# A change to a kernel

A Trainium2 kernel in Tile for eight cores. Each change is traced through the code before it is run; then its result is given, and at the end why.

## The inputs

From the reference program:

~~~python
D_MODEL = 2048
BATCH = 1
SEQ = 512
DEPTH = 1
CTX_LEN = 256
GRID_W = 64
D_MIX = D_MODEL
W_CONV = D_MIX // 2
W_LRU = D_MIX - W_CONV
N_CONV_GROUPS = 16
N_LRU_HEADS = 16
LRU_HEAD_DIM = W_LRU // N_LRU_HEADS
CONV_A_WIDTH = 3
CONV_A_LEFT = 1
CONV_B_WIDTH = 4
CONV_B_LEFT = 2
LRU_C = 8.0
N_DIR = 2
D_IN_PROJ = 4 * W_CONV + 2 * W_LRU
EPS = 1e-6
kernel_name = "hybrid_conv_rglru_parallel_heads_dit"
_drawn_inputs = setup_float32
def setup_float32(seed: int = 0) -> dict:
    key = jax.random.key(0)
    ks = jax.random.split(key, 20)
    f = jnp.float32
    nrm = lambda k, s, sc: jax.random.normal(k, s, f) * sc
    a0 = jax.random.uniform(ks[17], (DEPTH, N_DIR, W_LRU), f, 0.9, 0.999)
    s = a0 ** (1.0 / LRU_C)
    lru_lambda = jnp.log(s) - jnp.log1p(-s)
    return {
        "x": nrm(ks[0], (BATCH, SEQ, D_MODEL), 1.0),
        "c": nrm(ks[1], (BATCH, D_MODEL), 1.0),
        "ctx": nrm(ks[2], (BATCH, CTX_LEN, D_MODEL), 1.0),
        "c_ctx": nrm(ks[3], (D_MODEL,), 1.0),
        "norm_g": 1.0 + nrm(ks[4], (DEPTH, D_MODEL), 0.02),
        "w_ada": nrm(ks[5], (DEPTH, D_MODEL, 3 * D_MODEL), 0.5 * D_MODEL ** -0.5),
        "b_ada": nrm(ks[6], (DEPTH, 3 * D_MODEL), 0.02),
        "w_in": nrm(ks[7], (DEPTH, D_MODEL, D_IN_PROJ), D_MODEL ** -0.5),
        "w_conv_a": nrm(ks[8], (DEPTH, CONV_A_WIDTH, W_CONV), CONV_A_WIDTH ** -0.5),
        "w_conv_b": nrm(ks[9], (DEPTH, CONV_B_WIDTH, W_LRU), CONV_B_WIDTH ** -0.5),
        "b_conv_b": nrm(ks[10], (DEPTH, W_LRU), 0.02),
        "lru_wa": nrm(ks[11], (DEPTH, N_DIR, N_LRU_HEADS, LRU_HEAD_DIM, LRU_HEAD_DIM), LRU_HEAD_DIM ** -0.5),
        "lru_ba": nrm(ks[12], (DEPTH, N_DIR, W_LRU), 0.02),
        "lru_wx": nrm(ks[13], (DEPTH, N_DIR, N_LRU_HEADS, LRU_HEAD_DIM, LRU_HEAD_DIM), LRU_HEAD_DIM ** -0.5),
        "lru_bx": nrm(ks[14], (DEPTH, N_DIR, W_LRU), 0.02),
        "lru_lambda": lru_lambda,
        "w_out": nrm(ks[15], (DEPTH, D_MIX, D_MODEL), D_MIX ** -0.5),
        "final_g": 1.0 + nrm(ks[16], (D_MODEL,), 0.02),
    }
def setup_float32(seed=0):
    import zlib
    import numpy as np
    out = dict(_drawn_inputs(seed))
    spreads = {}
    factors = {'norm_g': 5.216,
     'lru_ba': 200.0,
     'lru_bx': 200.0,
     'final_g': 22.976,
     'ctx': 48.584,
     'c_ctx': 64.0,
     'b_conv_b': 64.0,
     'lru_lambda': 24.328,
     'w_conv_b': 7.345,
     'lru_wa': 8.0,
     'lru_wx': 8.0}
    for name, (base, spread) in spreads.items():
        noise = np.random.default_rng([zlib.crc32(name.encode()), seed]).standard_normal(out[name].shape)
        drawn = base * np.exp(spread * noise) if base else spread * noise
        out[name] = __import__('jax').numpy.asarray(drawn.astype(out[name].dtype))
    for name, factor in factors.items():
        out[name] = (out[name] * factor).astype(out[name].dtype)
    return out
def setup_inputs():
    return {k: jnp.asarray(v).astype(jnp.bfloat16) for k, v in setup_float32(0).items()}
~~~

## The kernel

This version passes the check below. Lines that stand in the diff are not repeated here, as marked.

~~~python
import concourse.bass as bass
from concourse import mybir
from concourse.libnrt import CoreAddress, get_dma_mask_from_physical, logical_to_physical_core_id
from concourse.masks import make_identity
from concourse.replica_groups import get_cc_xor_peer_info
BF = mybir.dt.bfloat16
F32 = mybir.dt.float32
ACT = mybir.ActivationFunctionType
ALU = mybir.AluOpType
ALL = ("core_a", "core_b", "hbm")
COLS = ("hbm", "core_a", "core_b")
GROUPS = [list(range(8))]
EPS = 1e-6
POOL = [mybir.EngineType.Pool]
def input_shard_spec():
    return {
        "x": (None, None, "hbm"),
        "ctx": (None, None, "hbm"),
        "norm_g": (None, COLS),
        "w_in": (None, "hbm", None),
        "w_conv_a": (None, None, ALL),
        "w_conv_b": (None, None, ALL),
        "b_conv_b": (None, ALL),
        "lru_wa": (None, None, ALL, None, None),
        "lru_wx": (None, None, ALL, None, None),
        "lru_ba": (None, None, ALL),
        "lru_bx": (None, None, ALL),
        "lru_lambda": (None, None, ALL),
        "w_out": (None, None, COLS),
        "final_g": (COLS,),
    }
def physical(arm, rank):
    return logical_to_physical_core_id(arm.logical - arm.logical % 8 + rank, arm.node_id_4)
def kernel(tc, ins, outs):
    nc = tc.nc
    out = outs[0]
    with (
        tc.sbuf_pool(name="sb", bufs=1) as sb,
        tc.psum_pool(name="ps", bufs=1) as ps,
        tc.manual_schedule(),
    ):
        V, A, G, T = nc.vector, nc.scalar, nc.gpsimd, nc.tensor
        dma = nc.sync.dma_start
        def after(inst, other):
            tc.add_manual_dep(
                inst.ins, other.ins.name, mybir.DependencyInfo(mybir.DependencyClass.Sync, mybir.DependencyReason.DATA), reason="pace the loads"
            )
            return inst
        xt = [sb.tile([128, 1024], BF, name=f"xt{i}") for i in range(6)]
        crow = sb.tile([128, 2, 16], BF, name="crow")
        def xload(i):
            src = ins["x"][0, 128 * i : 128 * i + 128, :] if i < 4 else ins["ctx"][0, 128 * i - 512 : 128 * i - 384, :]
            return dma(out=xt[i][:], in_=src)
        wssf = sb.tile([128, 16, 2, 129], F32, name="wss")
        wss = wssf[:].bitcast(BF)
        rfinf = wssf[:].rearrange("p k s c -> p (k s) c")
        rfin = rfinf.bitcast(BF)
        rss = sb.tile([128, 6], F32, name="rss")
        allS = sb.tile([128, 8, 4], F32, name="allS")
        allH = sb.tile([128, 8, 4], F32, name="allH")
        rv_ = {s: sb.tile([128, 512], BF, name=f"rv{s}") for s in range(6)}
        rvc = sb.tile([128, 256], BF, name="rvc")
        rbias = sb.tile([128, 2], F32, name="rbias")
        yall = [sb.tile([128, 8, 512], BF, name="yall0"), sb.tile([128, 8, 512], BF, name="yall1")]
        G.memset(wssf[:, :, 0, 128:129], 0.0)
# ... lines 66 to 71 stand in the diff
        dma(out=prow[2:50, :], in_=ins["b_ada"][0, :].rearrange("(j p) -> j p", p=128))
        prow2 = sb.tile([12, 128], BF, name="prow2")
        adav = ins["w_ada"][0, :, :].rearrange("(p k) c -> p k c", k=16)
# ... lines 75 to 86 stand in the diff
        def winload(s, k0=0, k1=8):
            return dma(out=win[s][:, k0:k1, :], in_=wv[:, k0:k1, bass.ds(jS * 256 + 1024 * s, 256)])
        winload(4, 0, 4)
        dma(out=prow2[0:2, :], in_=ins["lru_ba"][0])
        dma(out=prow2[2:4, :], in_=ins["lru_bx"][0])
# ... lines 92 to 104 stand in the diff
            sems=20,
        ) as cc:
            def pair_send(dst, src, sem):
                for arm in tc.SwitchCoreId(POOL, n=128):
                    peer = get_cc_xor_peer_info(arm.logical, 1, node_id_4=arm.node_id_4)
                    cc.remote_dma(dst, src, remote_sem=cc.sems[sem], pid=peer.peer_pid, routing_id=peer.peer_routing_id, dma_engine_mask=peer.peer_dma_mask)
                cc.wait_inc(cc.sems[sem], 16, acquire=[dst])
            def allgather(dst, src, sem):
                inc = cc.remote_dma_broadcast_einops(dst, src, remote_sem=cc.sems[sem], repeat="R p f -> S p R f")
                cc.wait_inc(cc.sems[sem], inc, acquire=[dst])
            ident = sb.tile([128, 128], BF, name="ident")
            make_identity(nc, ident[:])
            G.dma_start(out=prow[0:2, :], in_=ins["norm_g"][0, :].rearrange("(j p) -> j p", p=128))
            ones = sb.tile([128, 128], BF, name="ones")
            G.memset(ones[:], 1.0)
            eps = sb.tile([128, 1], F32, name="eps")
            G.memset(eps[:], EPS)
            mhalf = sb.tile([128, 6], F32, name="mhalf")
            G.memset(mhalf[:], -0.5)
            wbd = sb.tile([128, 2, 2, 128], BF, name="wbd")
            G.memset(wbd[:], 0.0)
            vl = sb.tile([128, 8, 67], BF, name="vl")
            vc = sb.tile([128, 259], BF, name="vc")
            G.memset(vl[:], 0.0)
            G.memset(vc[:], 0.0)
            tmask = sb.tile([12, 64], BF, name="tmask")
            G.memset(tmask[:], 1.0)
            for base, cm, st_ in ((-9, 1, 1), (72, -1, -1), (-7, 1, 0), (10, -1, 0)):
# ... lines 133 to 146 stand in the diff
                V.tensor_add(rs[:, lo:hi], ss[:, lo:hi], rss[:, lo:hi])
                V.tensor_scalar(rs[:, lo:hi], rs[:, lo:hi], 1.0 / 2048, EPS, op0=ALU.mult, op1=ALU.add)
                G.tensor_tensor(rs[:, lo:hi], rs[:, lo:hi], mhalf[:, lo:hi], op=ALU.pow)
            def bank(name, tag="B"):
                return ps.tile([128, 512], F32, name=name, tag=tag, bufs=4)
            warm = bank("warm")
            def spin(n):
                for _ in range(n):
                    T.matmul(warm[:].rearrange("p (a b) -> p a b", a=4), ident[:], ident[:].unsqueeze(1).broadcast_to([128, 4, 128]), start=True, stop=True)
            th = sb.tile([128, 2, 16], F32, name="th")
            sc2 = sb.tile([128, 16, 2], BF, name="sc2")
            ch = sb.tile([128, 2, 16], F32, name="ch")
            prm = sb.tile([128, 2], F32, name="prm")
            bad = sb.tile([128, 3, 2], F32, name="bad")
            b1 = sb.tile([128, 2], F32, name="b1")
# ... lines 162 to 169 stand in the diff
            def ada(w, pa):
                for j in range(2):
                    for k in range(16):
                        last = T.matmul(pa[:, j, :], w[:, k, 128 * j : 128 * j + 128], sc2[:, k, :], start=(k == 0), stop=(k == 15))
                return last
# ... lines 175 to 212 stand in the diff
            hb = sb.tile([128, 4], F32, name="hb")
            wah = sb.tile([128, 3], F32, name="wah")
            dgb = sb.tile([128, 4, 128], BF, name="dgb")
# ... lines 216 to 222 stand in the diff
            half = lambda t: t[:].rearrange("p (j h) f -> p j h f", h=2)[:, :, bass.ds(halfV, 1), :].rearrange("p j h f -> p j (h f)")
            V.tensor_copy(sown[:], half(allS))
            sq3 = sumsq(3)
            pair_send(rss[:, 0:4], ss[:, 0:4], 0)
            scl = lambda t, k, v: t[:, k // 2, (k % 2) * 2 + v : (k % 2) * 2 + v + 1]
            hT = sb.tile([128, 8, 512], BF, name="hT")
            hT2 = sb.tile([128, 8, 512], BF, name="hT2")
            hTc = sb.tile([128, 8, 256], BF, name="hTc")
            for k in range(8):
                if k < 6:
# ... lines 233 to 242 stand in the diff
            def fold(p, src, n=512):
                T.matmul(p[:, 0:n], ident[:], src, start=False, stop=True)
            def proj(s, off, x=None, last=True, **kw):
                p = bank(f"p{s}")
                pmm(p, s, off, hT2 if x is None else x, 0, 512, last, **kw)
                return p
            sn = {s: sb.tile([128, 512], BF, name=f"sn{s}") for s in range(6)}
            snc = sb.tile([128, 256], BF, name="snc")
            r8 = lambda ap: ap.rearrange("p (a b) -> p a b", a=8)
            after(dma(out=wss[:, 0:8, 0, 0:256], in_=adav[:, 0:8, bass.ds(colS, 256)]), sq3)
            dma(out=wss[:, 8:16, 0, 0:256], in_=adav[:, 8:16, bass.ds(colS, 256)])
            w5 = winload(5)
# ... lines 255 to 263 stand in the diff
                G.tensor_scalar(dgb[:, j, :], ident[:], wb(j), None, op0=ALU.mult)
            ev4 = A.activation(sn[4][:], pvp[:], ACT.Identity)
            pair_send(rss[:, 4:6], ss[:, 4:6], 1)
            pair_send(rv_[4][:], sn[4][:], 2)
            dR = sb.tile([128, 6, 128], BF, name="dR")
            for i in range(4):
                V.tensor_scalar_mul(dR[:, i, :], ident[:], rs[:, i : i + 1])
            tpc = [ps.tile([128, 4, 256], BF, name=f"tpc{m}", tag="A", bufs=4) for m in range(2)]
            for i in range(2):
                for k in range(8):
                    T.transpose(tpc[k // 4][:, k % 4, 128 * i : 128 * i + 128], xt[4 + i][:, 128 * k : 128 * k + 128], ident[:])
            pvo = bank("pvo")
            pmm(pvo, 4, own, hT, 0, 512, last=False, ks=(0, 1, 2, 3))
            pR = bank("pR", "A")
            T.matmul(pR[:], ones[:], dR[:, 0:4, :].rearrange("p a b -> p (a b)"), start=True, stop=True)
            pmm(pvo, 4, own, hT, 0, 512, last=False, ks=(4, 5, 6, 7), first=False)
            Rb = sb.tile([128, 768], BF, name="Rb")
            for k in range(4):
                V.tensor_scalar_mul(hTc[:, k, :], tpc[0][:, k, :], scl(sown, k, 1))
                A.activation(hTc[:, 4 + k, :], tpc[1][:, k, :], ACT.Identity, scale=scl(sown, 4 + k, 1))
                if k == 1:
                    A.activation(Rb[:, 0:512], pR[:], ACT.Identity)
            for k in range(4):
                V.tensor_mul(hT2[:, k, :], hT[:, k, :], Rb[:, 0:512])
                if k == 1:
                    rstd(4, 6)
            pah = ps.tile([128, 2, 2], F32, name="pah", tag="A", bufs=4)
            ada(wss[:, :, 0, :], pah)
# ... lines 292 to 298 stand in the diff
                V.tensor_scalar_mul(dR[:, i, :], ident[:], rs[:, i : i + 1])
            pcx = bank("pcx", "A")
            pmm(pcx, 4, oth, hTc, 0, 256)
            A.activation(snc[:], pcx[:, 0:256], ACT.Identity)
# ... lines 303 to 314 stand in the diff
            def shift(k):
                if k >= 4:
                    A.activation(hT2[:, k, :], hT2[:, k, :], ACT.Identity, bias=scl(shown, k, 0))
                else:
                    V.tensor_scalar(hT2[:, k, :], hT2[:, k, :], scl(shown, k, 0), None, op0=ALU.add)
            pbias = ps.tile([128, 2, 2], F32, name="pbias", tag="A", bufs=4)
            for m in range(2):
# ... lines 322 to 363 stand in the diff
            winload(0)
# ... lines 365 to 371 stand in the diff
            av = [sb.tile([128, 768], F32, name=f"av{d}") for d in range(2)]
            tau = [sb.tile([128, 768], F32, name=f"tau{d}") for d in range(2)]
            st = [sb.tile([128, 768], BF, name=f"st{d}") for d in range(2)]
# ... lines 375 to 400 stand in the diff
            yb = sb.tile([128, 512], BF, name="yb")
# ... lines 402 to 420 stand in the diff
                for k in range(16):
                    T.matmul(pgc[:, j : j + 1], wgt[:, k, 128 * j : 128 * j + 128], sc2[:, k, 0:1], start=(k == 0), stop=(k == 15))
            V.tensor_add(gcol[:], pgc[:], bad[:, 2, :])
            for j in range(2):
                V.tensor_scalar_mul(dg[:, j, :], ident[:], gcol[:, j : j + 1])
            pgo = proj(3, own)
            pgr = ps.tile([128, 256], F32, name="pgr", tag="A", bufs=4)
            T.matmul(pgr[:], ones[:], dg[:].rearrange("p a b -> p (a b)"), start=True, stop=True)
# ... lines 429 to 493 stand in the diff
                    addr = CoreAddress.from_physical(dst)
                    slot = (me % 2) * 4 + me // 2
                    cc.remote_dma(
                        rfinf[:, 8 * i + slot, :],
                        osbf[:, i, :],
                        remote_sem=cc.sems[15 + i],
                        pid=addr.pnc,
                        routing_id=addr.rid,
                        dma_engine_mask=get_dma_mask_from_physical(physical(arm, me), dst),
                    )
                    if me == 0:
                        total = sum(bin(get_dma_mask_from_physical(physical(arm, r), dst)).count("1") for r in range(8))
                        cc.wait_inc(cc.sems[15 + i], total, acquire=[rfinf[:, 8 * i : 8 * i + 8, :]])
            def finish(i, between=None):
                V.tensor_reduce(
# ... lines 509 to 520 stand in the diff
            ship(0)
            out_a(1)
            ship(1)
            out_b(2)
            out_a(2)
# ... lines 526 to 531 stand in the diff
~~~

## The check

Each version is built for the chip and then run in the instruction-level simulator with its race detector on. The run must end, and the outputs must be finite and agree with the reference within bounds. A version can fail by a data race, a semaphore race, a deadlock, NaN or inf, wrong values, a read of memory that it has not written, or a refusal by the build. The simulator fills memory that was never written with NaN and refuses most reads of bytes that still belong to an earlier tile. Tile gives a tile its slot at its first write; tiles of one tag take their slots in the order in which the code first writes them, while other ready work may be reordered; a deadlock over slots is found when the kernel is built. The race detector takes semaphore waits and drains, with what follows from them, as order. Queue order serves between TensorE's matmuls and transposes, except in the row-tile case below; on another engine it does not order a compute instruction's write after an earlier compute instruction's read, whatever the distance. It also counts as data races, when nothing orders them, two engines on one PSUM bank and 32-partition quadrant, reads included; two matmuls from different row tiles of one tiling mode into one bank and quadrant; and two Pool instructions in which different Q7 cores both read or both write the same 16 partitions, the cores being counted from each operand's start partition. A wait on an engine's compute instruction covers its earlier compute instructions. Most reads of SBUF or PSUM bytes last written under another tensor's name are refused, padding included.

## Change 1, to the kernel above

~~~diff
--- before.py
+++ after.py
@@ -66,6 +66,7 @@
         prow = sb.tile([50, 128], BF, name="prow")
         lam = sb.tile([2, 128], BF, name="lam")
         xload(0)
+        xload(1)
         dma(out=crow[:, 0, :], in_=ins["c"][0, :].rearrange("(p k) -> p k", k=16))
         dma(out=crow[:, 1, :], in_=ins["c_ctx"][:].rearrange("(p k) -> p k", k=16))
         dma(out=lam[:], in_=ins["lru_lambda"][0])
@@ -75,12 +76,12 @@
         wgt = sb.tile([128, 16, 256], BF, name="wsc", tag="wgt")
         pidA = A.partition_id()
         colA = (pidA % 2) * 1024 + (pidA // 2) * 256
-        for h in range(2):
-            A.dma_start(out=wgt[:, 8 * h : 8 * h + 8, :], in_=adav[:, 8 * h : 8 * h + 8, bass.ds(colA + 2048, 256)])
+        for k0, k1 in ((0, 8), (8, 16)):
+            A.dma_start(out=wgt[:, k0:k1, :], in_=adav[:, k0:k1, bass.ds(colA + 2048, 256)])
         pid = nc.sync.partition_id()
         jS = pid // 2
         colS = (pid % 2) * 1024 + jS * 256
-        for i in range(1, 4):
+        for i in range(2, 4):
             xload(i)
         win = [sb.tile([128, 8, 256], BF, name=f"win{s}", tag=f"win{s}") for s in range(6)]
         wv = ins["w_in"][0, :, :].rearrange("(k p) c -> p k c", p=128)
@@ -92,13 +93,14 @@
         dma(out=prow2[4:7, :], in_=ins["w_conv_a"][0])
         dma(out=prow2[7:11, :], in_=ins["w_conv_b"][0])
         dma(out=prow2[11:12, :], in_=ins["b_conv_b"][:, :])
+        pidV = V.partition_id()
+        halfV = pidV % 2
+        colV = halfV * 8 + (pidV // 2) * 2
+        colX = (pidV // 2) * 256
         pidT = T.partition_id()
         own = (pidT % 2) * 128
         oth = 128 - own
         colT = (pidT // 2) * 256
-        pidV = V.partition_id()
-        halfV = pidV % 2
-        colV = halfV * 8 + (pidV // 2) * 2
         with tc.collective(
             replica_groups=GROUPS,
             shared_outs=[t[:] for t in (rss, allS, allH, rvc, rbias, *yall, *rv_.values(), wssf)],
@@ -133,14 +135,13 @@
                 G.affine_select(out=tmask[:], in_=tmask[:], pattern=[[st_, 64]], compare_op=ALU.is_ge, fill=0.0, base=base, channel_multiplier=cm)
             cu = sb.tile([128, 8, 66], BF, name="cu")
             G.memset(cu[:], 0.0)
-            G.memset(wssf[:, :, 1, :], 0.0)
             junk = sb.tile([128, 1], F32, name="junk")
             sqa = sb.tile([128, 1024], BF, name="sqa")
             sqv = sb.tile([128, 1024], BF, name="sqv")
             ss = sb.tile([128, 6], F32, name="ss")
             rs = sb.tile([128, 6], F32, name="rs")
             def sumsq(i):
-                if i != 1 and i != 5:
+                if i not in (0, 1, 5):
                     return A.activation(sqa[:], xt[i][:], ACT.Square, accum_out=ss[:, i : i + 1])
                 return V.scalar_tensor_tensor(sqv[:], xt[i][:], 1.0, xt[i][:], op0=ALU.mult, op1=ALU.mult, accum_out=ss[:, i : i + 1])
             def rstd(lo, hi):
@@ -162,8 +163,9 @@
             sp = sb.tile([128, 2], F32, name="sp")
             m4 = sb.tile([128, 2], F32, name="m4")
             p2 = sb.tile([128, 2], F32, name="p2")
-            plam = ps.tile([128, 2], BF, name="plam", tag="B", bufs=4)
-            ppr = ps.tile([128, 50], BF, name="ppr", tag="B", bufs=4)
+            b1p = sb.tile([128, 2], F32, name="b1p")
+            ppl = ps.tile([128, 52], BF, name="ppl", tag="B", bufs=4)
+            ppr, plam = ppl[:, 0:50], ppl[:, 50:52]
             tpk = [ps.tile([128, 2, 512], BF, name=f"tpk{m}", tag="A", bufs=4) for m in range(4)]
             ms = sb.tile([128, 2, 2], F32, name="ms")
             msh = sb.tile([128, 2, 2], F32, name="msh")
@@ -175,38 +177,38 @@
             def xtrans(i):
                 for k in range(8):
                     T.transpose(tpk[k // 2][:, k % 2, 128 * i : 128 * i + 128], xt[i][:, 128 * k : 128 * k + 128], ident[:])
-            spin(5)
-            T.transpose(plam[:], lam[:], ident[0:2, 0:2])
-            spin(6)
-            T.transpose(ppr[:], prow[:], ident[0:50, 0:50])
+            pa = [ps.tile([128, 2], F32, name=f"pa{j}", tag="B", bufs=4) for j in range(2)]
+            spin(3)
+            T.transpose(plam, lam[:], ident[0:2, 0:2])
+            xtrans(0)
+            spin(1)
+            xtrans(1)
             A.activation(junk[:], eps[:], ACT.Softplus)
-            A.activation(sp[:], plam[:], ACT.Softplus, scale=-1.0)
+            A.activation(sp[:], plam, ACT.Softplus, scale=-1.0)
             A.activation(th[:], crow[:], ACT.Tanh, scale=0.5)
+            sumsq(0)
             V.tensor_scalar(ch[:], crow[:], 0.5, None, op0=ALU.mult)
             V.tensor_scalar_mul(m4[:], sp[:], -4.0)
             V.tensor_scalar_mul(p2[:], sp[:], 2.0)
+            T.transpose(ppr, prow[:], ident[0:50, 0:50])
             for v in range(2):
                 V.scalar_tensor_tensor(sc2[:, :, v], th[:, v, :], 1.0, ch[:, v, :], op0=ALU.add, op1=ALU.mult)
-            sumsq(0)
-            xtrans(0)
             V.tensor_copy(prm[:], ppr[:, 0:2])
             V.tensor_copy(bad[:], ppr[:, 2:50].rearrange("p (s q) -> p s q", s=3)[:, :, bass.ds(colV, 2)])
             V.tensor_scalar_add(b1[:], bad[:, 1, :], 1.0)
-            pa = ps.tile([128, 2, 2], F32, name="pas", tag="B", bufs=4)
-            lastpa = ada(wgt, pa)
-            spin(2)
-            for j in range(2):
-                V.tensor_scalar(ms[:, j, :], pa[:, j, :], b1[:, j : j + 1], prm[:, j : j + 1], op0=ALU.add, op1=ALU.mult)
+            V.tensor_mul(b1p[:], b1[:], prm[:])
+            for k in range(16):
+                for j in range(2):
+                    lastpa = T.matmul(pa[j][:], wgt[:, k, 128 * j : 128 * j + 128], sc2[:, k, :], start=(k == 0), stop=(k == 15))
+            A.activation(ms[:, 1, :], pa[1][:], ACT.Identity, scale=prm[:, 1:2], bias=b1p[:, 1:2])
+            V.tensor_scalar(ms[:, 0, :], pa[0][:], b1[:, 0:1], prm[:, 0:1], op0=ALU.add, op1=ALU.mult)
             allgather(allS[:], ms[:].rearrange("p a b -> p (a b)"), 10)
             after(winload(4, 4, 8), lastpa)
             xload(4)
             xload(5)
-            for i in range(1, 4):
+            sumsq(1)
+            for i in range(2, 4):
                 xtrans(i)
-            ppr2 = ps.tile([128, 12], BF, name="ppr2", tag="B", bufs=4)
-            T.transpose(ppr2[:], prow2[:], ident[0:12, 0:12])
-            pwt = ps.tile([128, 64], F32, name="pwt", tag="B", bufs=4)
-            T.matmul(pwt[:], prow2[:], tmask[:], start=True, stop=True)
             prq = sb.tile([128, 12], F32, name="prq")
             wt = sb.tile([128, 64], F32, name="wt")
             wtl = sb.tile([128, 2, 64], F32, name="wtl")
@@ -216,7 +218,6 @@
             dga = sb.tile([128, 3, 128], BF, name="dga")
             wb = lambda j: prq[:, 7 + j : 8 + j]
             bcv = prq[:, 11:12]
-            sumsq(1)
             sumsq(2)
             sown = sb.tile([128, 4, 4], F32, name="sown")
             shown = sb.tile([128, 4, 4], F32, name="shown")
@@ -233,10 +234,6 @@
                     V.tensor_scalar_mul(hT[:, k, :], tpk[k // 2][:, k % 2, :], scl(sown, k, 0))
                 else:
                     A.activation(hT[:, k, :], tpk[k // 2][:, k % 2, :], ACT.Identity, scale=scl(sown, k, 0))
-            V.tensor_copy(prq[:], ppr2[:])
-            V.tensor_copy(wt[:], pwt[:])
-            V.tensor_scalar_mul(hb[:], prq[:, 0:4], 0.5)
-            V.tensor_scalar_mul(wah[:], prq[:, 4:7], 0.5)
             def pmm(p, s, off, x, lo, n, last=True, ks=(0, 1, 2, 3, 4, 5, 6, 7), first=True):
                 for k in ks:
                     T.matmul(p[:, 0:n], win[s][:, k, bass.ds(off, 128)], x[:, k, lo : lo + n], start=(first and k == ks[0]), stop=(k == ks[-1] and last))
@@ -255,9 +252,16 @@
             for h in range(2):
                 for w, nm in enumerate(("lru_wa", "lru_wx")):
                     dma(out=wbd[64 * h : 64 * h + 64, :, w, 64 * h : 64 * h + 64], in_=ins[nm][0, :, h].rearrange("d i j -> i d j"))
-            spin(2)
             pvp = proj(4, oth, hT, ks=(0, 1, 2, 3, 6, 4, 7, 5))
+            ppr2 = ps.tile([128, 12], BF, name="ppr2", tag="B", bufs=4)
+            T.transpose(ppr2[:], prow2[:], ident[0:12, 0:12])
+            pwt = ps.tile([128, 64], F32, name="pwt", tag="B", bufs=4)
+            T.matmul(pwt[:], prow2[:], tmask[:], start=True, stop=True)
             rstd(0, 4)
+            V.tensor_copy(prq[:], ppr2[:])
+            V.tensor_copy(wt[:], pwt[:])
+            V.tensor_scalar_mul(hb[:], prq[:, 0:4], 0.5)
+            V.tensor_scalar_mul(wah[:], prq[:, 4:7], 0.5)
             sumsq(4)
             after(w5, sumsq(5))
             for j in range(4):
@@ -292,7 +296,6 @@
             for j in range(2):
                 lastmod = V.tensor_scalar(msh[:, j, :], pah[:, j, :], bad[:, 0, j : j + 1], None, op0=ALU.add)
             allgather(allH[:], msh[:].rearrange("p a b -> p (a b)"), 11)
-            after(winload(3), lastmod)
             G.tensor_mul(hT2[:, 7, :], hT[:, 7, :], Rb[:, 0:512])
             fold(pvo, rv_[4][:])
             for i in (4, 5):
@@ -303,12 +306,10 @@
             pair_send(rvc[:], snc[:], 5)
             pcv = bank("pcv", "A")
             pmm(pcv, 4, own, hTc, 0, 256)
-            V.tensor_tensor(vl[:, :, 2:66], r8(pvo[:]), r8(Rb[:, 0:512]), op=ALU.mult)
-            for k in (4, 5, 6):
+            for k in (4, 5):
                 V.tensor_mul(hT2[:, k, :], hT[:, k, :], Rb[:, 0:512])
             pRc = bank("pRc", "A")
             T.matmul(pRc[:, 0:256], ones[:], dR[:, 4:6, :].rearrange("p a b -> p (a b)"), start=True, stop=True)
-            A.activation(Rb[:, 512:768], pRc[:, 0:256], ACT.Identity)
             V.tensor_copy(shown[:], half(allH))
             shb = sb.tile([128, 8, 2], BF, name="shb")
             V.tensor_copy(shb[:].rearrange("p a v -> p (a v)"), shown[:].rearrange("p a b -> p (a b)"))
@@ -322,42 +323,63 @@
                 for k in range(8):
                     T.matmul(pbias[:, m, :], win[4][:, k, 128 * m : 128 * m + 128], shb[:, k, :], start=(k == 0), stop=(k == 7))
             bsb = sb.tile([128, 2, 2], F32, name="bsb")
-            for k in (0, 4, 1, 5, 2, 6, 3, 7):
-                shift(k)
-                if k == 1:
-                    V.tensor_copy(bsb[:, 1, :], pbias[:, bass.ds(1 - halfV, 1), :].rearrange("p a b -> p (a b)"))
-                    bcp = V.tensor_copy(bsb[:, 0, :], pbias[:, bass.ds(halfV, 1), :].rearrange("p a b -> p (a b)"))
+            V.tensor_mul(hT2[:, 6, :], hT[:, 6, :], Rb[:, 0:512])
+            vcf = sb.tile([128, 256], F32, name="vcf")
+            shift(0)
+            shift(4)
+            A.activation(Rb[:, 512:768], pRc[:, 0:256], ACT.Identity)
+            shift(1)
+            V.tensor_copy(bsb[:, 1, :], pbias[:, bass.ds(1 - halfV, 1), :].rearrange("p a b -> p (a b)"))
+            bcp = V.tensor_copy(bsb[:, 0, :], pbias[:, bass.ds(halfV, 1), :].rearrange("p a b -> p (a b)"))
+            shift(5)
+            V.tensor_tensor(vl[:, :, 2:66], r8(pvo[:]), r8(Rb[:, 0:512]), op=ALU.mult)
+            V.tensor_add(vcf[:], pcv[:, 0:256], rvc[:])
+            V.tensor_mul(vc[:, 2:258], vcf[:], Rb[:, 512:768])
+            shift(6)
+            shift(7)
+            shift(2)
+            shift(3)
             pair_send(rbias[:], bsb[:, 1, :], 4)
-            wgt = sb.tile([128, 16, 256], BF, name="wgt", tag="wgt")
-            after(winload(1), bcp)
-            dma(out=wgt[:], in_=adav[:, :, bass.ds(colS + 4096, 256)])
+            after(winload(3), bcp)
+            winload(1)
+            G.memset(wssf[:, :, 1, :], 0.0)
             for j in range(3):
                 G.tensor_scalar(dga[:, j, :], ident[:], wah[:, j : j + 1], None, op0=ALU.mult)
-            vcf = sb.tile([128, 256], F32, name="vcf")
-            V.tensor_add(vcf[:], pcv[:, 0:256], rvc[:])
-            V.tensor_mul(vc[:, 2:258], vcf[:], Rb[:, 512:768])
             pqp = bank("pqp")
-            pmm(pqp, 5, oth, hT2, 0, 512, last=False, ks=(0, 4, 1, 5, 2))
+            pmm(pqp, 5, oth, hT2, 0, 512, last=False, ks=(0, 4, 1, 5))
+            pcl = bank("pcl", "A")
+            for j in range(4):
+                T.matmul(r8(pcl[:]), dgb[:, j, :], vl[:, :, j : j + 64], start=(j == 0), stop=(j == 3))
             pcc = bank("pcc", "A")
             for j in range(4):
                 T.matmul(pcc[:, 0:256], dgb[:, j, :], vc[:, j : j + 256], start=(j == 0), stop=(j == 3))
-            pcl = bank("pcl", "A")
-            for j in range(4):
-                T.matmul(r8(pcl[:]), dgb[:, j, :], vl[:, :, j : j + 64], start=(j == 0), stop=(j == 3))
-            pmm(pqp, 5, oth, hT2, 0, 512, ks=(6, 3, 7), first=False)
+            pmm(pqp, 5, oth, hT2, 0, 512, last=False, ks=(6, 2), first=False)
             btot = sb.tile([128, 2], F32, name="btot")
             xb = sb.tile([128, 1024], BF, name="xb")
             V.tensor_add(btot[:], bsb[:, 0, :], rbias[:])
-            for v in (1, 0):
-                V.tensor_scalar(wtl[:, v, :], wt[:], btot[:, v : v + 1], bcv, op0=ALU.mult, op1=ALU.add)
+            V.tensor_scalar(wtl[:, 0, :], wt[:], btot[:, 0:1], bcv, op0=ALU.mult, op1=ALU.add)
+            V.tensor_tensor(r8(xb[:, 256:768]), r8(pcl[:]), wtl[:, 0, :].unsqueeze(1).broadcast_to([128, 8, 64]), op=ALU.add)
+            V.tensor_scalar(wtl[:, 1, :], wt[:], btot[:, 1:2], bcv, op0=ALU.mult, op1=ALU.add)
             V.tensor_scalar(xb[:, 0:256], pcc[:, 0:256], wtl[:, 1, 32:33], None, op0=ALU.add)
             V.tensor_add(xb[:, 0:2], pcc[:, 0:2], wtl[:, 1, 0:2])
             V.tensor_add(xb[:, 254:256], pcc[:, 254:256], wtl[:, 1, 62:64])
-            A.activation(xb[:, 768:1024], xb[:, 0:256], ACT.Identity)
-            V.tensor_tensor(r8(xb[:, 256:768]), r8(pcl[:]), wtl[:, 0, :].unsqueeze(1).broadcast_to([128, 8, 64]), op=ALU.add)
+            G.tensor_copy(xb[:, 768:1024], xb[:, 0:256])
+            tg = [[sb.tile([128, 768], F32, name=f"tg{d}{w}") for w in range(2)] for d in range(2)]
+            def gates(lat, d):
+                lo_x, n = (256, 512) if lat else (0, 256)
+                for w in range(2):
+                    pg = bank("pg", "A")
+                    T.matmul(pg[:, 0:n], wbd[:, d, w, :], xb[:, lo_x : lo_x + n], start=True, stop=True)
+                    lo = (256 if d == 0 else 0) if lat else (0 if d == 0 else 512)
+                    A.activation(tg[d][w][:, lo : lo + n], pg[:, 0:n], ACT.Tanh, scale=0.5, bias=hb[:, 2 * w + d : 2 * w + d + 1])
+            gates(True, 0)
+            pmm(pqp, 5, oth, hT2, 0, 512, ks=(7, 3), first=False)
+            gates(False, 0)
             ev5 = V.tensor_copy(sn[5][:], pqp[:])
             pair_send(rv_[5][:], sn[5][:], 3)
-            after(winload(2), ev5)
+            wgt = sb.tile([128, 16, 256], BF, name="wgt", tag="wgt")
+            after(dma(out=wgt[:], in_=adav[:, :, bass.ds(colS + 4096, 256)]), ev5)
+            winload(2)
             wout = sb.tile([128, 16, 256], BF, name="wout")
             wov = ins["w_out"][0, :, :].rearrange("(q p) c -> p q c", p=128)
             dma(out=wout[:, 8:16, :], in_=wov[:, 8:16, :])
@@ -365,7 +387,6 @@
             dma(out=wout[:, 0:8, :], in_=wov[:, 0:8, :])
             fgb = sb.tile([128, 256], BF, name="fgb")
             dma(out=fgb[:], in_=ins["final_g"][:].partition_broadcast(128))
-            tg = [[sb.tile([128, 768], F32, name=f"tg{d}{w}") for w in range(2)] for d in range(2)]
             qn = sb.tile([128, 512], F32, name="qn")
             tq = sb.tile([128, 512], F32, name="tq")
             qs = sb.tile([128, 512], BF, name="qs")
@@ -375,26 +396,19 @@
             bv = [sb.tile([128, 768], BF, name=f"bv{d}") for d in range(2)]
             ix = [sb.tile([128, 768], BF, name=f"ix{d}") for d in range(2)]
             hv = [sb.tile([128, 768], BF, name=f"hv{d}") for d in range(2)]
-            def gates(lat, d):
-                lo_x, n = (256, 512) if lat else (0, 256)
-                for w in range(2):
-                    pg = bank("pg", "A")
-                    T.matmul(pg[:, 0:n], wbd[:, d, w, :], xb[:, lo_x : lo_x + n], start=True, stop=True)
-                    lo = (256 if d == 0 else 0) if lat else (0 if d == 0 else 512)
-                    A.activation(tg[d][w][:, lo : lo + n], pg[:, 0:n], ACT.Tanh, scale=0.5, bias=hb[:, 2 * w + d : 2 * w + d + 1])
             def decay(d):
                 A.activation(av[d][:], tg[d][0][:], ACT.Exp, scale=m4[:, d : d + 1], bias=m4[:, d : d + 1])
                 A.activation(tau[d][:], tg[d][0][:], ACT.Tanh, scale=p2[:, d : d + 1], bias=p2[:, d : d + 1])
                 V.scalar_tensor_tensor(ix[d][:], tg[d][1][:], 1.0, xb[:, 256 * d : 256 * d + 768], op0=ALU.add, op1=ALU.mult)
+                V.scalar_tensor_tensor(ix[d][:], av[d][:], 1.0, ix[d][:], op0=ALU.add, op1=ALU.mult)
+            def drive(d):
+                (G if d else V).tensor_mul(bv[d][:], ix[d][:], st[d][:])
             def scan(d):
-                V.tensor_mul(ix[d][:], ix[d][:], st[d][:])
-                V.scalar_tensor_tensor(bv[d][:], av[d][:], 1.0, ix[d][:], op0=ALU.add, op1=ALU.mult)
                 o = slice(None) if d == 0 else slice(None, None, -1)
                 V.tensor_tensor_scan(hv[d][:, o], av[d][:, o], bv[d][:, o], 0.0, op0=ALU.mult, op1=ALU.add)
             gcol = sb.tile([128, 2], F32, name="gcol")
             dg = sb.tile([128, 2, 128], BF, name="dg")
             gtb = sb.tile([128, 256], BF, name="gtb")
-            gf = sb.tile([128, 512], F32, name="gf")
             tgg = sb.tile([128, 512], F32, name="tgg")
             gs = sb.tile([128, 512], F32, name="gs")
             cs = sb.tile([128, 512], BF, name="cs")
@@ -402,19 +416,18 @@
             def gate_fold(lo, hi):
                 for q in range(lo, hi):
                     G.tensor_mul(wout[:, q, :], wout[:, q, :], gtb[:])
-            gates(False, 0)
-            gates(True, 0)
             decay(0)
             pqo = proj(5, own)
+            gates(True, 1)
             gates(False, 1)
-            gates(True, 1)
+            V.tensor_add(qn[:], pqo[:], rv_[5][:])
             decay(1)
             pgp = proj(3, oth)
             V.tensor_copy(sn[3][:], pgp[:])
             pair_send(rv_[3][:], sn[3][:], 6)
-            V.tensor_add(qn[:], pqo[:], rv_[5][:])
             for d in range(2):
                 A.activation(st[d][:], tau[d][:], ACT.Sqrt, scale=0.0625)
+            drive(1)
             A.activation(tq[:], qn[:], ACT.Tanh, scale=0.5)
             pgc = ps.tile([128, 2], F32, name="pgc", tag="A", bufs=4)
             for j in range(2):
@@ -429,65 +442,75 @@
             A.activation(gtb[:], pgr[:], ACT.Identity)
             pcp = proj(1, oth)
             A.activation(sn[1][:], pcp[:], ACT.Identity)
-            gate_fold(8, 10)
             pair_send(rv_[1][:], sn[1][:], 7)
-            gate_fold(10, 14)
+            drive(0)
             scan(0)
+            scan(1)
+            gsum = sb.tile([128, 512], F32, name="gsum")
+            V.scalar_tensor_tensor(qs[:], tq[:], 1.0, qn[:], op0=ALU.add, op1=ALU.mult)
+            V.tensor_add(yb[:], hv[0][:, 256:768], hv[1][:, 0:512])
+            V.tensor_mul(yb[:], yb[:], qs[:])
+            V.tensor_add(gsum[:], pgo[:], rv_[3][:])
+            gate_fold(8, 11)
             pco_ = proj(1, own)
-            V.tensor_add(gf[:], pgo[:], rv_[3][:])
-            A.activation(tgg[:], gf[:], ACT.Tanh, scale=0.5)
+            A.activation(tgg[:], gsum[:], ACT.Tanh, scale=0.5)
+            allgather(yall[1][:], yb[:], 12)
             pup = proj(2, oth)
             A.activation(sn[2][:], pup[:], ACT.Identity)
             pair_send(rv_[2][:], sn[2][:], 8)
-            gate_fold(14, 16)
             V.tensor_add(cs[:], pco_[:], rv_[1][:])
-            V.scalar_tensor_tensor(qs[:], tq[:], 1.0, qn[:], op0=ALU.add, op1=ALU.mult)
-            scan(1)
+            gate_fold(11, 14)
             pbp = proj(0, oth)
             A.activation(sn[0][:], pbp[:], ACT.Identity)
             A.activation(junk[:], eps[:], ACT.Sqrt)
             pair_send(rv_[0][:], sn[0][:], 9)
-            gate_fold(0, 3)
-            V.tensor_add(yb[:], hv[0][:, 256:768], hv[1][:, 0:512])
-            V.tensor_mul(yb[:], yb[:], qs[:])
-            allgather(yall[1][:], yb[:], 12)
-            gate_fold(3, 8)
-            V.scalar_tensor_tensor(gs[:], tgg[:], 1.0, gf[:], op0=ALU.add, op1=ALU.mult)
+            gate_fold(14, 16)
+            gate_fold(0, 2)
+            V.scalar_tensor_tensor(gs[:], tgg[:], 1.0, gsum[:], op0=ALU.add, op1=ALU.mult)
             hs = lambda t: slice(256 * t, 256 * t + 256)
             r4 = lambda ap: ap.rearrange("p (a b) -> p a b", a=4)
             ya = [sb.tile([128, 256], BF, name=f"ya{t}") for t in range(2)]
             bg = sb.tile([128, 512], BF, name="bg")
+            su = sb.tile([128, 512], F32, name="su")
+            sbb = sb.tile([128, 512], F32, name="sbb")
             for t in range(2):
                 puo = bank("puo")
-                pmm(puo, 2, own, hT2, 256 * t, 256, last=False)
-                fold(puo, rv_[2][:, hs(t)], 256)
+                pmm(puo, 2, own, hT2, 256 * t, 256)
                 pbo = bank("pbo")
-                pmm(pbo, 0, own, hT2, 256 * t, 256, last=False)
-                fold(pbo, rv_[0][:, hs(t)], 256)
+                pmm(pbo, 0, own, hT2, 256 * t, 256)
                 ct = cu[:, 4 * t : 4 * t + 4, :]
-                V.tensor_tensor(ct[:, :, 1:65], r4(puo[:, 0:256]), r4(cs[:, hs(t)]), op=ALU.mult)
+                V.tensor_add(su[:, hs(t)], puo[:, 0:256], rv_[2][:, hs(t)])
+                V.tensor_tensor(ct[:, :, 1:65], r4(su[:, hs(t)]), r4(cs[:, hs(t)]), op=ALU.mult)
                 pz = bank("pz")
                 for j in range(3):
                     T.matmul(r4(pz[:, 0:256]), dga[:, j, :], ct[:, :, j : j + 64], start=(j == 0), stop=(j == 2))
-                V.tensor_mul(bg[:, hs(t)], pbo[:, 0:256], gs[:, hs(t)])
+                V.tensor_add(sbb[:, hs(t)], pbo[:, 0:256], rv_[0][:, hs(t)])
+                V.tensor_mul(bg[:, hs(t)], sbb[:, hs(t)], gs[:, hs(t)])
                 V.tensor_mul(ya[t][:], pz[:, 0:256], bg[:, hs(t)])
                 allgather(yall[0][:, :, hs(t)], ya[t][:], 13 + t)
+                gate_fold(2 + 3 * t, 5 + 3 * t)
             osbf = sb.tile([128, 4, 129], F32, name="osb")
             osb = osbf[:].bitcast(BF)
             sqo = sb.tile([128, 256], BF, name="sqo")
             po = [ps.tile([128, 256], F32, name=f"po{i}", tag="A", bufs=4) for i in range(4)]
             def out_b(i):
-                T.matmul(po[i][:], ident[:], xt[i][:, bass.ds(colT, 256)], start=True, stop=False)
+                if i == 3:
+                    T.matmul(po[i][:], ident[:], xt[i][:, bass.ds(colT, 256)], start=True, stop=False)
                 for r in range(8):
-                    T.matmul(po[i][:], yall[1][:, r, 128 * i : 128 * i + 128], wout[:, 8 + r, :], start=False, stop=False)
+                    T.matmul(po[i][:], yall[1][:, r, 128 * i : 128 * i + 128], wout[:, 8 + r, :], start=(i < 3 and r == 0), stop=False)
             def out_a(i):
                 for r in range(8):
                     T.matmul(po[i][:], yall[0][:, r, 128 * i : 128 * i + 128], wout[:, r, :], start=False, stop=(r == 7))
+            xo = [sb.tile([128, 256], F32, name=f"xo{i}") for i in range(3)]
             tot = sb.tile([128, 4], F32, name="tot")
             fin = [sb.tile([128, 8, 256], BF, name=f"fin{i}", tag=f"win{(4, 5, 3, 1)[i]}") for i in range(4)]
             def ship(i):
-                A.activation(sqo[:], po[i][:], ACT.Square, accum_out=osbf[:, i, 128:129])
-                V.tensor_mul(osb[:, i, 0:256], po[i][:], fgb[:])
+                res = po[i]
+                if i < 3:
+                    res = xo[i]
+                    V.tensor_add(res[:], po[i][:], xt[i][:, bass.ds(colX, 256)])
+                A.activation(sqo[:], res[:], ACT.Square, accum_out=osbf[:, i, 128:129])
+                V.tensor_mul(osb[:, i, 0:256], res[:], fgb[:])
                 for arm in tc.SwitchCoreId(POOL, n=128):
                     me = arm.logical % 8
                     dst = physical(arm, 0)
@@ -509,12 +532,14 @@
                     tot[:, i : i + 1], rfinf[:, 8 * i : 8 * i + 8, 128:129].rearrange("p a b -> p (a b)"), axis=mybir.AxisListType.X, op=ALU.add
                 )
                 A.activation(tot[:, i : i + 1], tot[:, i : i + 1], ACT.Sqrt, scale=1.0 / 2048, bias=eps[:])
-                if between is not None:
-                    ship(between)
                 V.reciprocal(tot[:, i : i + 1], tot[:, i : i + 1])
-                for e in range(2):
-                    V.tensor_scalar_mul(fin[i][:, 4 * e : 4 * e + 4, :], rfin[:, 8 * i + 4 * e : 8 * i + 4 * e + 4, 0:256], tot[:, i : i + 1])
-                    dma(out=out[0, 128 * i : 128 * i + 128, 1024 * e : 1024 * e + 1024], in_=fin[i][:, 4 * e : 4 * e + 4, :].rearrange("p a b -> p (a b)"))
+                n = 4 if i == 3 else 2
+                w = 8 // n
+                for e in range(n):
+                    V.tensor_scalar_mul(fin[i][:, w * e : w * e + w, :], rfin[:, 8 * i + w * e : 8 * i + w * e + w, 0:256], tot[:, i : i + 1])
+                    dma(out=out[0, 128 * i : 128 * i + 128, 256 * w * e : 256 * w * e + 256 * w], in_=fin[i][:, w * e : w * e + w, :].rearrange("p a b -> p (a b)"))
+                    if e == 0 and between is not None:
+                        ship(between)
             out_b(0)
             out_b(1)
             out_a(0)
@@ -526,6 +551,7 @@
             finish(0, 2)
             out_b(3)
             out_a(3)
-            finish(1, 3)
+            ship(3)
+            finish(1)
             finish(2)
             finish(3)
~~~

### Trace

1. Hunks in order.
- `xload(1)` goes earlier. The wgt loads are respelled. `colX` is new on Vector.
- `wssf[:, :, 1, :]` loses its early memset.
- `sumsq(0)` goes to Vector.
- plam and ppr share one tag-B tile `ppl`. `pa` becomes two tag-B tiles, and `ms` is split between Scalar and Vector through `b1p`.
- ppr2, pwt and their copies move after pvp.
- `winload(3)` moves behind `bcp`. vl, vcf, vc and the Rb tail copy are reordered between shifts.
- The wssf memset reappears before dga. pcl comes before pcc, and pqp splits into three runs around `gates`. The xb tail copy goes to Pool. The second wgt load waits for ev5.
- `decay`, `drive` and `scan` are regrouped, with `drive(1)` on Pool. The yb allgather comes earlier, `gf` becomes `gsum`, and the gate_fold ranges change.
- The folds for puo and pbo become Vector adds into su and sbb.
- The residual for i<3 is added in `ship` through `xo`. `finish` has new splits, and ship(3) precedes finish(1).

2. `ppl`: could Tensor write ppr while Scalar reads plam in the same bank? `T.transpose(ppr, ...)` follows `A.activation(sp[:], plam, ...)` in code. Both views belong to one tile, so Tile's same-bank tracking inside a tensor makes the transpose wait. plam starts at byte 100, a word boundary, with two 2-byte elements. ppr has 50, an even count. The Trainium skill's PSUM page says such transposes write whole words, and no pair straddles the two views. plam is not read afterwards. The wait is on sp, which needs only plam, so there is no cycle.

3. `pa`: k runs 0..15 with j inside. The starts are at k=0 in each of two banks, so neither start clears the other's bits. Scalar computes `pa*prm + b1p` with b1p = b1·prm, which equals (pa+b1)·prm. It reads bank pa1 while Vector reads pa0. `prm` and `b1p` are written by Vector earlier.

4. Tag B order is warm, ppl, pa0, pa1, pvp, ppr2, pwt, pvo, pqp, pqo, pgp, pgo, pcp, pco_, pup, pbp, puo, pbo, pz, puo, pbo, pz. With four slots:
- pvp needs the last spin, already past on Tensor.
- ppr2 needs the readers of ppl; pwt and pvo need the ms reads.
- pqp needs ev4, the prq copy or the wt copy, whichever frees its slot first; pcp needs ev5; pco_ needs qn, now before decay(1).
- pup needs the sn[3] copy. pbp needs the sn[1] copy or `gsum`, whichever frees its slot first; Vector issues `gsum` once rv_[3] lands from pair_send 6, earlier on Pool.
- The first puo, pbo, pz need the other of those two reads, cs, sn[2]. The second need sn[0], su of t=0, sbb of t=0.
Every release precedes its claimant in code, with no later user behind it.

5. Tag A: after tpk come tpc0, tpc1, pR, pah, pcx, pcv, pRc, pbias, pcl, pcc, then the pg tiles. pcl takes pcx's slot, freed by snc. pcc takes pRc's or pbias's, freed by the Rb copy or `bcp`, since `bcp` stands before vcf on Vector. The two pg of gates(True,0) take the other of these two and pcv's, freed by vcf. gates(False,0) takes pcl and pcc, whose readers are the xb adds it needs anyway. The ring does not stick.

6. Does the new Tensor order deadlock? gates(True,0) stalls Tensor until xb[256:768], which needs pcl and wtl. wtl needs btot, from rbias and pair_send 4, whose source bsb comes from pbias. None of these needs the last pqp run. The pqp runs cover 0,4,1,5 then 6,2 then 7,3, with start only at k=0 and stop only at 3.

7. Rb[:, 512:768] is now copied after shift(4). Its reader, the vc multiply, is later in code. vcf reads rvc after pair_send(5), also earlier in code. hT2[6] is multiplied before Scalar's shift(6). hb and prq are written before gates and dgb use them.

8. The late `G.memset(wssf[:, :, 1, :], 0.0)`: can a peer's `remote_dma` into rank 0's rfinf land before it and be zeroed? The peer's ship(0) follows out_a(0), which needs rank 0's ya[0] from allgather 13. ya[0] comes from pz, whose matmuls read `dga`. The dga scalings follow the memset on Pool, and by the check's rule Tensor's wait on them covers the earlier memset. Other ranks read these rows in finish without a remote fill, and there the memset still comes before, so no NaN is read. The s=0 rows hold the w_ada load plus the early memset of column 128. This suspicion closes on the dga chain.

9. The Pool tail copy writes xb[768:1024]. gates reads only up to 768, and decay(1) reads 256:1024 later through a tracked dependency. Copy, memset and drive(1) all start at partition 0, so each Q7 core keeps its own partitions. All their operands are in SBUF, legal for GpSimd.

10. Arithmetic: ix = (tg+1)·xb, then ·(av+1), then ·st gives the old product with one rounding moved. `drive(1)` follows both Sqrt writes in code and precedes scan(1). Scan writes are unchanged.

11. Pool order: drive(1) precedes allgather 12, so yb's need for bv[1] is not behind the allgather's block. All ranks run the same order, and no semaphore index is reused: 12 for yb, 8 and 9 after it. gate_fold covers 8–10, 11–13, 14–15, 0–1, 2–4, 5–7, so all sixteen once.

12. su and sbb each add one PSUM operand to rv_[2] or rv_[0], after pair_sends 8 and 9. `hs(t)` selects 256 columns on both sides.

13. Output: for i<3, out_b starts at r=0 and ship adds `xt[i][:, ds(colX,256)]`. colX is pid//2·256, as colT is. For i=3 the identity matmul keeps the start. finish with n=4, w=2 writes columns 512e..512e+512, e=3 ending at 2048; with n=2 it writes 1024 each. ship(3) follows out_a(3), and ship(2) still follows out_a(2).

14. The sync queue: winload(3) waits for bcp, wgt for ev5. Neither waits on data queued behind it: win5 and wbd loads come earlier. The new wgt tile waits for the early ada readers, already done.

15. Space: growth is su and sbb (4 KiB), xo (3 KiB) and b1p. A sum of the named tiles gives about 200 to 204 KB of about 212,800 bytes, leaving more than 5 KiB.

16. Forecast: no fault follows from the lines. The riskiest new access is the late wssf memset against remote writes, closed by the dga reads that feed ya. A pass is expected.

Verdict before the run: it passes the check (chance of passing: 82 in 100).

### Result

The version passed the check.

## Why change 1 passed

A near version read memory that it had not written, or went out of bounds:

~~~text
concourse.bass_interp.WorkerFailure: Worker process crashed during simulation: 5 (exit code 1), 7 (exit code 1), 8 (exit code 1)
Worker 5 raised RuntimeError: Attempt to read data for sbuf tensor st1_1368 (id: 104) accessed memory that's uninitialized
(The other workers' errors are in this exception's `raised`, and on stderr.)
~~~

From that version to this one:

~~~diff
--- before.py
+++ after.py
@@ -426,7 +426,7 @@
             V.tensor_copy(sn[3][:], pgp[:])
             pair_send(rv_[3][:], sn[3][:], 6)
-            drive(1)
             for d in range(2):
                 A.activation(st[d][:], tau[d][:], ACT.Sqrt, scale=0.0625)
+            drive(1)
             A.activation(tq[:], qn[:], ACT.Tanh, scale=0.5)
             pgc = ps.tile([128, 2], F32, name="pgc", tag="A", bufs=4)
~~~

The order could most easily have broken at `drive(1)`. The change takes the `st` product out of `scan` and, for d=1, runs it on Pool: `(G if d else V).tensor_mul(bv[d][:], ix[d][:], st[d][:])`. `st[1]` has one printed writer, `A.activation(st[d][:], tau[d][:], ACT.Sqrt, scale=0.0625)`. Tile orders a read only after writes that stand earlier in the code, so what protects the product is that `drive(1)` follows the Sqrt loop. Pool then waits for Scalar's d=1 write, and `scan(1)` on Vector waits for `bv[1]`.

The near version differs only in placing `drive(1)` before that loop. There the read has no earlier writer, no wait can be formed, and the later Sqrt can only be ordered behind the read. The message names `st1_1368`, "uninitialized", on Worker 5, with workers 7 and 8 also crashed. That matches this single tile, and the `drive(1)` product is the only instruction in the code that reads it. In the kernel before the change the product stood inside `scan(d)`, called well after the Sqrt loop. The deciding rule comes from the code's order and Tile's dependency tracking; the message confirms that the bytes were unwritten.

On a chip. No chip run of this version is shown, and a pass in the simulator leaves that open.

The trace in hindsight. Step 10 decided it: "`drive(1)` follows both Sqrt writes in code and precedes scan(1)" is the fact that the near version lacks. No step's conclusion proved false. One reason in step 5 is wrong: `gates(False, 0)` reads only `xb[:, 0:256]`, so the add that frees `pcl` is one that `gates(True, 0)`, earlier on Tensor, needs, and not `gates(False, 0)` itself. The last step ranked the late `wssf` memset as the riskiest access rather than `st[1]`; its closing chain through `dga`, `pz` and allgather 13 holds in the code. The pass settles that the slots of steps 4 and 5 do not deadlock and that the space of step 15 fits, both of which the build decides; a recount of the named tiles puts the space in the same range as the estimate. Step 5 stops at the `pg` tiles and leaves `pgc`, `pgr` and `po` uncounted; the build found no deadlock there.

To carry over. When a change splits a step out of a helper and moves it to another engine, check for every operand that its writer stands earlier in the code than the new call, since Tile draws no wait on a later write.
